# A change to a kernel

A Trainium2 kernel in raw Bass. Each change is traced through the code before it is run; then its result is given, and at the end why.

## The inputs

From the reference program:

~~~python
D_MODEL = 1024
BATCH = 1
SEQ = 512
DEPTH = 2
GRID_W = 64
CTX_LEN = 256
N_MIXERS = 2
N_A_LAYERS = (DEPTH + 1) // 2
N_B_LAYERS = DEPTH // 2
CHUNK = 64
EPS = 1e-6
N_MOD = 6
A_HEADS = 8
A_DK = D_MODEL // 16
A_DV = D_MODEL // 8
A_PROJ = 2 * A_HEADS * A_DK + 2 * A_HEADS * A_DV + 4 * A_HEADS
CONV_W = 5
B_HEADS = 8
B_DK = D_MODEL // B_HEADS
B_DV = D_MODEL // B_HEADS
B_PROJ = 2 * B_HEADS * B_DK + 2 * B_HEADS * B_DV
ROPE_BASE = 10000.0
N_EXPERTS = 16
EXPERT_FF = D_MODEL
CAPACITY_FACTOR = 2
DEPTH_2 = 1
MIX_WIDTH = D_MODEL
DA_HEADS = 4
DA_QK_DIM = 64
DA_V_DIM = 2 * DA_QK_DIM
DA_WIDTH = DA_HEADS * DA_V_DIM
GLA_HEADS = 4
GLA_V_DIM = 64
GLA_K_DIM = GLA_V_DIM // 2
GLA_WIDTH = GLA_HEADS * GLA_V_DIM
GLA_GATE_RANK = 16
GLA_GATE_NORM = 16.0
GLA_CHUNK = 64
POOL_WINDOWS = (2, 4, 8, 16)
POOL_GROUPS = 4
POOL_WIDTH = MIX_WIDTH - DA_WIDTH - GLA_WIDTH
POOL_GROUP_DIM = POOL_WIDTH // POOL_GROUPS
DA_Q_COLS = DA_HEADS * 2 * DA_QK_DIM
DA_V_COLS = DA_WIDTH
def setup_inputs(seed=0):
    out = dict(first_inputs(seed))
    for name, value in second_inputs(seed + 1).items():
        if name != "x":
            out[name + "_2"] = value
    return out
def setup_inputs(seed=0):
    import zlib
    import numpy as np
    out = dict(_drawn_inputs(seed))
    spreads = {}
    factors = {'norm_mix_g': 4.553,
     'norm_ffn_g': 4.888,
     'mlstm_conv_b': 8.0,
     'mlstm_igate_b': 8.0,
     'mlstm_head_norm_g': 5.833,
     'ret_group_norm_g': 8.0,
     'lambda_vecs_2': 5.166,
     'gla_gate_b_2': 5.596}
    for name, (base, spread) in spreads.items():
        noise = np.random.default_rng([zlib.crc32(name.encode()), seed]).standard_normal(out[name].shape)
        drawn = base * np.exp(spread * noise) if base else spread * noise
        out[name] = jnp.asarray(drawn.astype(out[name].dtype))
    for name, factor in factors.items():
        out[name] = (out[name] * factor).astype(out[name].dtype)
    return out
~~~

## The kernel

This version passes the check below. Parts that the changes do not touch are left out, as marked.

~~~python
from contextlib import ExitStack
import numpy as np
import concourse.bass as bass
from concourse import mybir
F32 = mybir.dt.float32
U32 = mybir.dt.uint32
ACT = mybir.ActivationFunctionType
ALU = mybir.AluOpType
AX_X = mybir.AxisListType.X
P = 128
D = 1024
KT = D // P
# ... lines 13 to 28 left out
GLA_HEADS, GLA_DK, GLA_DV, GLA_RANK, GLA_CHUNK = 4, 32, 64, 16, 64
# ... lines 30 to 44 left out
BOTH = ((0, LAT), (LAT, TOK))
LATENT = ((0, LAT),)
# ... lines 47 to 92 left out
    def squares(act, sig, c=None):
# ... lines 94 to 112 left out
class Feed:
    SLOTS = 4
    def __init__(self, nc, ctx, name, layers, slots=None):
        self.layers = layers
        self.first = [0]
        for w, _, _ in layers:
            self.first.append(self.first[-1] + w.shape[0])
# ... lines 120 to 123 left out
        self.sig = Signals(nc, name)
# ... lines 125 to 127 left out
    def place(self, g):
        layer = max(n for n in range(len(self.layers)) if self.first[n] <= g)
        return layer, g - self.first[layer]
    def chunks(self):
        return self.layers[self.at][0].shape[0]
    def slot(self, c):
        _, kt, cols = self.layers[self.at]
        return self.slots[:, (self.first[self.at] + c) % self.SLOTS, 0:kt * cols].rearrange("p (k n) -> p k n", k=kt)
    def fill(self, sp, free, limit=None):
        end = min(self.first[-1], self.first[self.at] + free + self.SLOTS, limit or self.first[-1])
# ... lines 138 to 143 left out
    def wait(self, eng, c):
        g = self.first[self.at] + c
# ... lines 146 to 154 left out
        self.K, self.dram, self.sig, self.parts = K, dram, sig, parts
        self.w = sb("ada_w", [P, KT, D])
        self.row = sb("ada_row", [P, D // 4])
        self.ps, self.ps_t = pb("ada_ps", [P, 512]), pb("ada_pst", [P, 512])
    def products(self, pe, n, landed):
        sig = self.sig
# ... lines 161 to 175 left out
        sig, K = self.sig, self.K
# ... lines 177 to 193 left out
class SideModulations(Modulations):
    PIECES = 4
    def __init__(self, nc, ctx, K, dram, sig, name, parts, room=None, blocks=None):
        sb = lambda n, s: ctx.enter_context(nc.sbuf_tensor(f"{name}_{n}", s, F32))
        self.K, self.dram, self.sig, self.parts = K, dram, sig, parts
# ... lines 199 to 201 left out
        self.bank = bank = ctx.enter_context(nc.psum_tensor(f"{name}_ada_ps", [P, 512], F32))
        self.ps, self.ps_t = bank[:, 0:256], bank[:, 256:512]
# ... lines 204 to 210 left out
        sig = self.sig
# ... lines 212 to 229 left out
class LateShift:
    CUTS = ((0, 4), (4, 6), (6, 8))
    def __init__(self, nc, K, dram, sixth, last):
        self.K, self.dram, self.sig, self.rooms = K, dram, Signals(nc, "late"), (sixth, last)
# ... lines 234 to 239 left out
    def borrow(self, row, bank):
        self.row, self.ps, self.ps_t = row, bank[:, 0:256], bank[:, 256:512]
    def tensor(self, pe):
        sig = self.sig
# ... lines 244 to 265 left out
def first_stage(nc, K, dram, prefetch):
    sig = Signals(nc, "first")
# ... lines 268 to 277 left out
                for n, (a, b) in enumerate(halves):
                    sp.dma_start(K.x[:, a:b], dram["x"][:, a:b]).then_inc(sig[f"x_{n}"], 16)
                sp.dma_start(K.ident[:], dram["ident"]).then_inc(sig["ident"], 16)
                for n, (a, b) in enumerate(halves):
                    sp.dma_start(mods.w[:, a:b], dram["ada_w"][0, 1][:, a:b]).then_inc(sig[f"w_{n}"], 16)
                prefetch(sp)
            @block.scalar
            def _(act):
                act.wait_ge(sig["vec"], 16)
                act.wait_ge(sig["cleared"], 1)
                for r, who in enumerate(("c", "c_ctx")):
                    ins = act.activation(K.cond[:, :, r], K.cols(who, KT), ACT.Silu)
                ins.then_inc(sig["cond"], 1)
                for k in range(KT):
                    if k % 4 == 0:
                        act.wait_ge(sig[f"x_{k // 4}"], 16)
                    act.activation(K.h[:, k], K.x[:, k], ACT.Square).then_inc(sig["squared"], 1)
                act.wait_ge(sig["summed"], 1)
                act.activation(K.sumsq[:], ps_q[:, 0:TOK], ACT.Copy).then_inc(sig["kept"], 1)
                act.wait_ge(sig["columns"], 1)
                act.activation(root, ps_c[:, 0:TT], ACT.Sqrt, bias=K.col("eps"), scale=1.0 / (32 * D)).then_inc(sig["root"], 1)
            @block.gpsimd
            def _(pool):
                pool.memset(K.ones[:], 1.0).then_inc(sig["ones"], 1)
            @block.tensor
            def _(pe):
                pe.wait_ge(sig["ones"], 1)
                for k in range(KT):
                    pe.wait_ge(sig["squared"], k + 1)
                    rows = slice(32 * (k % 4), 32 * (k % 4) + 32)
                    for a, b in BOTH:
                        mm = pe.matmul(ps_q[rows, a:b], K.ones[:, 0:32], K.h[:, k, a:b], start=(k < 4), stop=(k >= 4),
                                       skip_group_check=True)
                mm.then_inc(sig["summed"], 1)
                pe.wait_ge(sig["kept"], 1)
                for t in range(TT):
                    mm = pe.matmul(ps_c[:, t:t + 1], K.sumsq[:, t * P:(t + 1) * P], K.ones[:, 0:1], start=True, stop=True)
                mm.then_inc(sig["columns"], 1)
                pe.wait_ge(sig["cond"], 1)
                pe.wait_ge(sig["ident"], 16)
                mods.products(pe, 0, lambda k: pe.wait_ge(sig[f"w_{k // 4}"], 16) if k % 4 == 0 else None)
            @block.vector
            def _(dve):
                dve.memset(K.cond[:], 0.0).then_inc(sig["cleared"], 1)
                dve.wait_ge(sig["vec"], 16)
                dve.wait_ge(sig["root"], 1)
                dve.reciprocal(root, root)
                mods.evacuate(dve, 0)
    sig.release()
def seven(nc, K, dram, name, feed, rhs, sums, evacuate, make=True, by_token=False, mods=(), room=None, on_scalar=None,
          after=None, beside=None, limit=None, norm=None):
    _, kt, cols = feed.layers[feed.at]
    pair = by_token or cols == P
    half, hk = rhs.shape[2] // 2, kt // 2
    width = cols if pair else cols // 2
    groups = feed.chunks() // (2 if pair else 1)
    per = half // P if by_token else 1
    items = [(g, t) for g in range(groups) for t in range(per)]
    N = width if by_token else half
    sig = Signals(nc, name)
    beside = beside or {}
    T1, T2, T3, T4 = sums
    B = lambda j, i: rhs[:, j * hk:(j + 1) * hk, i * half:(i + 1) * half]
    def A(g, i, j):
        if pair:
            return feed.slot(2 * g + i)[:, j * hk:(j + 1) * hk, 0:width]
        return feed.slot(g)[:, j * hk:(j + 1) * hk, i * width:(i + 1) * width]
    def arrived(eng, g):
        for c in ((2 * g, 2 * g + 1) if pair else (g,)):
            feed.wait(eng, c)
    FIRST, LATER = (1, 2, 5, 6, 7, 3, 4), (1, 6, 5, 7, 2, 3, 4)
    order = lambda c: FIRST if c == 0 else LATER
    made = lambda c, p: 7 * c + order(c).index(p) + 1
    piece_at = ((1, 5, 9, 13), (21, 25, 29, 33)) if by_token else ((1, 3, 5, 8), (15, 17, 19, 22))
    piece_after = {divmod(at, 7): 4 * n + p for n in range(len(mods)) for p, at in enumerate(piece_at[n])}
    turned_in = {(3 * n + 2 if by_token else 2 * n + 1): n for n in range(len(mods))}
    with ExitStack() as ctx:
        S = ctx.enter_context(nc.sbuf_tensor(f"{name}_s", [P, 2, 3, hk, width], F32))
        keep = ctx.enter_context(nc.sbuf_tensor(f"{name}_keep", [P, 4, N], F32))
        first, fifth, U, V = (keep[:, n] for n in range(4))
# ... lines 358 to 363 stand in the diff
                norm.late.borrow(side.row, side.bank)
        with nc.Block() as block:
            @block.sync
            def _(sp):
                if "sync" in beside:
                    beside["sync"](sp, sig)
                feed.fill(sp, 0, limit)
                if side:
                    side.load(sp, 0)
                for c, (g, t) in enumerate(items):
                    if "sync_with" in beside:
                        beside["sync_with"](sp, c, lambda: sp.wait_ge(sig["product"], 7 * c))
                    for at in range(7):
                        m = piece_after.get((c, at))
                        if m is not None and m + 1 < 4 * len(mods):
                            side.load(sp, m + 1)
                    if t == per - 1 and feed.asked < (limit or feed.first[-1]):
                        sp.wait_ge(sig["product"], 7 * (c + 1))
                        feed.fill(sp, (g + 1) * (2 if pair else 1), limit)
            @block.gpsimd
            def _(pool):
                if "gpsimd" in beside:
                    beside["gpsimd"](pool, sig)
            @block.tensor
            def _(pe):
                if "tensor" in beside:
                    beside["tensor"](pe, sig)
                if norm:
                    norm.tensor(pe)
                for c, (g, t) in enumerate(items):
                    s1, s2, s4 = (S[:, g % 2, n] for n in range(3))
                    plan = {1: (0, A(g, 0, 0), B(0, 0), True), 6: (3, s2, T2, True), 5: (1, s1, T1, True),
                            7: (2, A(g, 1, 0), T3, True), 2: (0, A(g, 0, 1), B(1, 0), False),
                            3: (1, s4, B(1, 1), False), 4: (2, A(g, 1, 1), T4, False)}
                    for at, p in enumerate(order(c)):
                        b, w, x, begin = plan[p]
                        if p == 1:
                            arrived(pe, g)
                            if c >= 2:
                                pe.wait_ge(sig["c11"], c - 1)
                        elif p == 6:
                            pe.wait_ge(sig["s"], 4 * g + 3)
                            if make:
                                pe.wait_ge(sig["t"], 2)
                            if c >= 1:
                                pe.wait_ge(sig["u"], 2 * c - 1)
                        elif p == 5:
                            pe.wait_ge(sig["s"], 4 * g + 1)
                            if make:
                                pe.wait_ge(sig["t"], 1)
                            if c >= 2:
                                pe.wait_ge(sig["c12"], c - 1)
                        elif p == 7:
                            pe.wait_ge(sig["s"], 4 * g + 2)
                            if make:
# ... lines 419 to 425 stand in the diff
                            pe.wait_ge(sig["kept"], 2 * c + 2)
                        elif p == 4:
                            if make:
                                pe.wait_ge(sig["t"], 4)
                            pe.wait_ge(sig["c22"], c + 1)
                        for k in range(hk):
# ... lines 432 to 438 stand in the diff
                            side.piece(pe, piece_after[c, at])
                        if at == 5 and c in turned_in:
                            side.turn(pe, turned_in[c])
            @block.scalar
            def _(act):
                if norm:
                    norm.scalar(act)
                for c, (g, t) in enumerate(items):
                    act.wait_ge(sig["product"], made(c, 1))
                    if c >= 1:
                        act.wait_ge(sig["u"], 2 * c - 1)
                    act.activation(first, bank(c, 0), ACT.Copy).then_inc(sig["kept"], 1)
                    act.wait_ge(sig["product"], made(c, 5))
                    if c >= 1:
                        act.wait_ge(sig["u"], 2 * c)
                    act.activation(fifth, bank(c, 1), ACT.Copy).then_inc(sig["kept"], 1)
                    if on_scalar:
                        act.wait_ge(sig["product"], made(c, 2))
                        on_scalar(act, 2 * c, 0, half, bank(c, 0)).then_inc(sig["c11"], 1)
                    if "scalar" in beside:
                        beside["scalar"](act, sig, c)
            @block.vector
            def _(dve):
                step = Steps(dve, sig["dve"])
                def weight_sums(g):
                    arrived(dve, g)
                    if g >= 2:
                        dve.wait_ge(sig["product"], 7 * per * (g - 1))
                    s1, s2, s4 = (S[:, g % 2, n] for n in range(3))
                    dve.tensor_tensor(s1, A(g, 1, 0), A(g, 1, 1), ALU.add).then_inc(sig["s"], 1)
                    dve.tensor_tensor(A(g, 1, 0), A(g, 0, 0), A(g, 1, 0), ALU.subtract).then_inc(sig["s"], 1)
                    dve.wait_ge(sig["s"], 4 * g + 1)
                    dve.tensor_tensor(s2, s1, A(g, 0, 0), ALU.subtract).then_inc(sig["s"], 1)
                    dve.wait_ge(sig["s"], 4 * g + 3)
                    dve.tensor_tensor(s4, A(g, 0, 1), s2, ALU.subtract).then_inc(sig["s"], 1)
                if norm:
                    norm.vector(dve)
                    weight_sums(0)
                    norm.wait(dve, KT - 1)
                if make:
                    dve.tensor_tensor(T1, B(0, 1), B(0, 0), ALU.subtract).then_inc(sig["t"], 1)
                if not norm:
                    weight_sums(0)
                if make:
                    dve.wait_ge(sig["t"], 1)
                    dve.tensor_tensor(T2, B(1, 1), T1, ALU.subtract).then_inc(sig["t"], 1)
                    dve.tensor_tensor(T3, B(1, 1), B(0, 1), ALU.subtract).then_inc(sig["t"], 1)
                    dve.wait_ge(sig["t"], 2)
                    dve.tensor_tensor(T4, B(1, 0), T2, ALU.subtract).then_inc(sig["t"], 1)
                if "vector" in beside:
                    beside["vector"](dve, sig)
                for c, (g, t) in enumerate(items):
                    m = 2 * c
                    if by_token:
                        quads = {(0, 0): (t, 2 * g), (0, 1): (t + per, 2 * g), (1, 0): (t, 2 * g + 1), (1, 1): (t + per, 2 * g + 1)}
                    put = lambda i, k, psum, extra: (
                        evacuate(dve, step, *quads[i, k], psum, extra) if by_token else
                        evacuate(dve, step, m + i, k * half, (k + 1) * half, psum, extra))
                    dve.wait_ge(sig["product"], made(c, 6))
                    dve.wait_ge(sig["kept"], 2 * c + 1)
                    if c >= 1:
                        dve.wait_ge(sig["c21"], c)
                    dve.tensor_tensor(U, bank(c, 3), first, ALU.add).then_inc(sig["u"], 1)
                    dve.wait_ge(sig["kept"], 2 * c + 2)
                    dve.wait_ge(sig["u"], 2 * c + 1)
                    if c >= 1:
                        dve.wait_ge(sig["c22"], c)
                    dve.tensor_tensor(V, U, fifth, ALU.add).then_inc(sig["u"], 1)
                    dve.wait_ge(sig["u"], 2 * c + 2)
                    dve.wait_ge(sig["product"], made(c, 7))
                    put(1, 1, bank(c, 2), V).then_inc(sig["c22"], 1)
                    if c in turned_in:
                        side.keep_row(dve, turned_in[c])
                    if t == 0 and g + 1 < groups:
# ... lines 513 to 519 stand in the diff
                        side.finish(dve, turned_in[c])
                    dve.wait_ge(sig["product"], made(c, 4))
                    put(1, 0, bank(c, 2), U).then_inc(sig["c21"], 1)
                    if after:
                        after(dve, sig, c)
    feed.done()
    sig.release()
def four_sums(*rooms):
    out = []
    for room, n, half in rooms:
        for i in range(n):
            out.append(room[:, i * 4 * half:(i + 1) * 4 * half].rearrange("p (k t) -> p k t", k=4))
    return out
def tails(K):
    return [t[:, k:k + 4, LAT:TOK] for t in (K.x, K.h) for k in (0, 4)]
def silu_behind(out, width):
    def first(act, n, a, b, psum):
        return act.activation(out[:, n, a:b], psum, ACT.Silu)
    def others(act, sig, c):
        act.wait_ge(sig["c12"], c + 1)
        act.activation(out[:, 2 * c, width // 2:width], out[:, 2 * c, width // 2:width], ACT.Silu)
        act.wait_ge(sig["c21"], c + 1)
        act.activation(out[:, 2 * c + 1, 0:width], out[:, 2 * c + 1, 0:width], ACT.Silu)
    return first, others
def add_into(out):
    return lambda dve, step, n, a, b, psum, extra: plus(dve, out[:, n, a:b], psum, extra)
def plus(dve, out, psum, extra):
    if extra is None:
        return dve.tensor_copy(out, psum)
    return dve.tensor_tensor(out, psum, extra, ALU.add)
class Norm:
    def __init__(self, K, segments, gain, shift, given=False, late=None):
        self.K, self.segments, self.gain, self.shift, self.given, self.late = K, segments, gain, shift, given, late
        self.tiles = segments[-1][1] // P
    def begin(self, nc, ctx, sig, name, ps, columns):
        self.sig, self.ps, self.columns = sig, ps, columns
        sb = lambda n, s: ctx.enter_context(nc.sbuf_tensor(f"{name}_{n}", s, F32))
        self.root = sb("norm_root", [P, TT])
        self.diag = self.K.sumsq[:].rearrange("p (t i) -> p t i", i=P)
    def wait(self, eng, k):
        eng.wait_ge(self.sig["normed"], k + 1)
    def tensor(self, pe):
        K, sig = self.K, self.sig
        if not self.given:
            for t in range(self.tiles):
                mm = pe.matmul(self.columns[:, t:t + 1], K.sumsq[:, t * P:(t + 1) * P], K.ones[:, 0:1], start=True, stop=True)
            mm.then_inc(sig["norm_summed"], 1)
        pe.wait_ge(sig["norm_diag"], 1)
        for a, b in self.segments:
            mm = pe.matmul(self.ps[:, a:b], K.ones[:], self.K.sumsq[:, a:b], start=True, stop=True)
        mm.then_inc(sig["norm_spread"], 1)
        if self.late:
            self.late.tensor(pe)
    def scalar(self, act, meanwhile=None):
        K, sig = self.K, self.sig
        if not self.given:
            act.wait_ge(sig["norm_summed"], 1)
            act.activation(self.root[:, 0:self.tiles], self.columns[:, 0:self.tiles], ACT.Sqrt, bias=K.col("eps"),
                           scale=1.0 / D).then_inc(sig["norm_root"], 1)
        if meanwhile:
            meanwhile()
        if self.late:
            act.wait_ge(self.late.sig["made"], 1)
        if self.shift:
            for k in range(KT):
                act.wait_ge(sig["scaled"], k + 1)
                for r, (a, b) in enumerate(self.segments):
                    ins = act.activation(K.h[:, k, a:b], K.h[:, k, a:b], ACT.Identity, bias=self.shift(r, k))
                ins.then_inc(sig["normed"], 1)
    def vector(self, dve):
        K, sig, n = self.K, self.sig, self.tiles
        inverse = K.total[:, 0:n, 0]
        if not self.given:
            inverse = self.root[:, 0:n]
            dve.wait_ge(sig["norm_root"], 1)
            dve.reciprocal(inverse, inverse).then_inc(sig["norm_inverse"], 1)
            dve.wait_ge(sig["norm_inverse"], 1)
        dve.tensor_tensor(self.diag[:, 0:n], K.ident[:].unsqueeze(1).to_broadcast([P, n, P]),
                          inverse.unsqueeze(2).to_broadcast([P, n, P]), ALU.mult).then_inc(sig["norm_diag"], 1)
        dve.wait_ge(sig["norm_spread"], 1)
# ... lines 600 to 608 left out
class DoubleNorm:
    def __init__(self, K, once):
        self.K, self.once = K, once
    def begin(self, nc, ctx, sig, name, ps, columns):
        self.sig, self.ps = sig, ps
# ... lines 614 to 624 left out
        K, sig = self.K, self.sig
# ... lines 626 to 630 left out
        K, sig = self.K, self.sig
# ... lines 632 to 647 left out
def modulated_norm(K, layer, part, segments, given=False, late=None):
    return Norm(K, segments, lambda r, k: K.gain[:, layer, part, r, k, :],
                lambda r, k: K.mod[:, layer, r, 3 * part * KT + k, :], given, late)
# ... lines 651 to 682 left out
    sig = Signals(nc, name)
# ... lines 684 to 879 left out
        self.sig = Signals(nc, f"moe{layer}")
# ... lines 881 to 922 left out
def experts_stage(nc, K, dram, layer, segments, W):
# ... lines 924 to 934 left out
    with ExitStack() as ctx:
# ... lines 936 to 941 left out
        sig = W.sig
# ... lines 943 to 956 left out
        with ExitStack() as sub:
# ... lines 958 to 995 left out
            BANKS, DOWN_BANKS = 7, (2 * DOWN, 2 * DOWN + 1)
            bank = lambda u: (6 + u) % BANKS
# ... lines 998 to 1002 left out
            with nc.Block() as block:
# ... lines 1004 to 1028 left out
                def _(pe):
# ... lines 1030 to 1042 left out
                    def spread_result(batch, result, which, place, begin, done):
                        r = units[batch[0]][0]
                        groups = range(streams[r][2] // GROUP, streams[r][3] // GROUP)
                        for g in groups:
                            for u in batch:
                                dt = units[u][1]
                                quad = slice(32 * (dt // 2), 32 * (dt // 2) + 32)
                                mm = pe.matmul(ps[:, place(u), 0:span(u)], result[quad, g, (dt % 2) * P:(dt % 2 + 1) * P],
                                               onehot[quad, which, g, 0:span(u)], start=(begin and g == groups[0]),
# ... lines 1052 to 1054 left out
                    def add_last(batch):
# ... lines 1056 to 1058 left out
                        spread_result(batch, last_y, LAST % 2, bank, True, "turned")
# ... lines 1060 to 1155 left out
                def _(dve):
# ... lines 1157 to 1201 left out
                    for e in range(EXPERTS):
# ... lines 1203 to 1220 left out
                        elif e == LATE:
# ... lines 1222 to 1224 left out
                        elif e < LATE:
# ... lines 1226 to 1237 left out
                    for u in range(len(units)):
# ... lines 1239 to 1241 left out
                        add(u, bank(u)).then_inc(sig["summed"], 1)
# ... lines 1243 to 1260 left out
    ps = ctx.enter_context(nc.psum_tensor("gates_ps", [P, 1024], F32))
# ... lines 1262 to 1343 left out
def mlstm_values(nc, K, dram, feed, qk, v, o, gate_rows, gate_tok, gate_w, gate_w_landed, chunks, o_slots):
# ... lines 1345 to 1347 left out
    sig = Signals(nc, "v")
# ... lines 1349 to 1353 left out
    with ExitStack() as ctx:
# ... lines 1355 to 1357 left out
        ps = ctx.enter_context(nc.psum_tensor("v_ps", [P, 3, 512], F32))
        product = lambda u: ps[:, u % BUFFERS].rearrange("p (m n) -> p m n", m=2)
        with nc.Block() as block:
            @block.sync
            def _(sp):
                sp.dma_start(chunks["mask"][:], dram["mask"]).then_inc(chunks["sig"]["mask"], 16)
                feed.fill(sp, 0, feed.first[feed.at + 1])
# ... lines 1365 to 1432 left out
def convolve(K, qk, conv, dve, sig, c, before=0):
# ... lines 1434 to 1457 left out
    sig = chunks["sig"]
# ... lines 1459 to 1470 left out
    sig, E = chunks["sig"], chunks["E"]
# ... lines 1472 to 1478 left out
    sig, W = chunks["sig"], chunks["W"]
# ... lines 1480 to 1483 left out
def mlstm_attention(nc, K, dram, qk, v, o, gate_room, gate_tok, feed, o_slots, chunks):
    sig, E, W, decay = (chunks[n] for n in ("sig", "E", "W", "decay"))
# ... lines 1486 to 1489 left out
    with ExitStack() as ctx:
# ... lines 1491 to 1516 left out
        with nc.Block() as block:
            @block.sync
            def _(sp):
# ... lines 1520 to 1529 left out
                for c in range(2):
                    sp.wait_ge(sig["o_made"], 4 * (c + 3))
                    feed.fill(sp, 0, feed.first[feed.at] + c + 1)
# ... lines 1533 to 1641 left out
            def _(act):
                def first(h, q):
# ... lines 1644 to 1647 left out
                    ins.then_inc(sig["first"], 1)
# ... lines 1649 to 1672 left out
                for h in range(HEADS + 1):
# ... lines 1674 to 1678 left out
                    if h < HEADS:
                        first(h, 0)
# ... lines 1681 to 1686 left out
                    if h < HEADS:
                        first(h, 1)
# ... lines 1689 to 1694 left out
                    if h < HEADS:
                        first(h, 2)
# ... lines 1697 to 1702 left out
            def _(dve):
# ... lines 1704 to 1749 left out
                def second(h, q):
                    n = unit(h, q)
                    dve.wait_ge(sig["r"], n + 1)
                    dve.wait_ge(sig["first"], n + 1)
                    for b in range(2):
                        yv = y[h][:, 2 * q + b]
                        ins = dve.scalar_tensor_tensor(yv, out(n)[:, b, 1, 0:DV], r[:, n % 2, b, 1:2], yv, ALU.mult, ALU.add)
                    ins.then_inc(sig["normed"], 1)
# ... lines 1758 to 1772 left out
                for h in range(HEADS + 3):
                    if h >= 3:
                        scale_y(h - 3)
                    if h < HEADS:
                        invert(h, 0)
                        second(h, 0)
# ... lines 1779 to 1786 left out
                    if h < HEADS:
                        second(h, 1)
# ... lines 1789 to 1796 left out
                    if h < HEADS:
                        second(h, 2)
# ... lines 1799 to 1833 left out
def mlstm_projections(nc, K, dram, feed, qk, v, o, gate_room, gate_w, gate_w_landed):
    with ExitStack() as ctx:
# ... lines 1836 to 1842 left out
        with ExitStack() as early:
# ... lines 1844 to 1858 left out
            def convolve_now(dve, sig, c):
                if c == 0:
                    dve.wait_ge(sig["padded"], 1)
                if c < ROUNDS - 1:
                    for quad in ("c11", "c12", "c21", "c22"):
# ... lines 1864 to 1869 left out
            seven(nc, K, dram, "qk", feed, K.h, halves, evacuate, mods=[(0, 2), (0, 3)], after=convolve_now,
                  norm=modulated_norm(K, 0, 0, BOTH, given=True, late=late),
                  beside={"scalar": silu, "vector": clear, "sync": load_gates})
            late.sig.release()
class Rope:
# ... lines 1875 to 1913 left out
    def turn_q(self, q):
        def work(dve, sig, c):
# ... lines 1916 to 1919 left out
            elif c < 3:
# ... lines 1921 to 1923 left out
def retention_layer(nc, K, dram, W):
    SCALE = DV ** -0.5
    NL, NC = 7 * P, 5 * P
    with ExitStack() as ctx:
# ... lines 1928 to 1936 left out
        seven(nc, K, dram, "rk", feed, K.h, halves, add_into(k),
              norm=modulated_norm(K, 1, 0, BOTH, given=True))
# ... lines 1939 to 1942 left out
        with ExitStack() as sub:
# ... lines 1944 to 1946 left out
            first, others = silu_behind(g, LAT)
            seven(nc, K, dram, "rg", feed, latents, tails(K), add_into(g), make=False, on_scalar=first, after=rope.turn_q(q),
                  beside={"gpsimd": rope.load_q(q), "scalar": others}, limit=feed.first[4] + 2)
        sig = Signals(nc, "ret")
# ... lines 1951 to 2099 left out
def hybrid_tables(nc, ctx, dram, mixed):
    sb = lambda n, s: ctx.enter_context(nc.sbuf_tensor(f"hyt_{n}", s, F32))
    NB = 5 * P
# ... lines 2103 to 2121 left out
def hybrid_mixers(nc, K, dram, feed, f, v, mixed, T, sig):
    H, C, PAD = DA_HEADS, GLA_CHUNK, 16
    N, W, NB = LAT // C, GLA_HEADS * GLA_DV, 5 * P
    units = [(h, i) for h in range(H) for i in (range(LT) if h < H - 1 else reversed(range(LT)))]
    NUM = len(units)
    with ExitStack() as ctx:
# ... lines 2128 to 2134 left out
        b, to_end, decay = sb("b", [P, LAT]), sb("to_end", [P, LAT]), sb("decay", [P, N])
        ua, ub = sb("ua", [P, 2, PAD + LAT]), sb("ub", [P, 2, PAD + LAT])
        ps = ctx.enter_context(nc.psum_tensor("hym_ps", [P, 8, 512], F32))
# ... lines 2138 to 2149 left out
        with nc.Block() as block:
            @block.sync
            def _(sp):
# ... lines 2153 to 2159 left out
                for c in range(3):
                    if feed.asked < feed.first[-1]:
# ... lines 2162 to 2164 left out
            def _(pe):
# ... lines 2166 to 2221 left out
                def linear_scores(h):
                    if h == 1:
                        pe.wait_ge(sig["k_tok"], 1)
                    elif h >= 2:
# ... lines 2226 to 2239 left out
                def pool_product(t):
# ... lines 2241 to 2243 left out
                    pe.wait_ge(sig["grown"], N - 1 + t)
# ... lines 2245 to 2328 left out
                for u in range(NUM + 2):
# ... lines 2330 to 2333 left out
                    elif u == 4:
                        turn_k()
                    elif u == 5:
                        linear_scores(1)
                    elif u == 6:
                        linear_scores(3)
                    elif u < 10:
                        outer(2 * (u - 7) + 1)
                    elif u == 10:
                        outer(7)
                    elif u == 11:
                        pool_product(1)
                    elif u == 12:
# ... lines 2347 to 2351 left out
                    elif u == 4:
                        linear_scores(0)
                    elif u == 5:
                        linear_scores(2)
                    elif u < 10:
                        outer(2 * (u - 6))
                    elif u == 10:
                        pool_product(0)
                    elif u == 11:
                        linear_mix(0)
                    elif u == 14:
# ... lines 2363 to 2495 left out
            def _(dve):
# ... lines 2497 to 2502 left out
                def decays():
                    step(dve.tensor_tensor_scan(b[:], T["keep"][:], z[:], 0.0, ALU.mult, ALU.add))
                    dve.tensor_tensor(by_chunk(to_end), by_chunk(b)[:, :, C - 1:C].to_broadcast([P, N, C]), by_chunk(b),
# ... lines 2506 to 2516 left out
                def grow(n):
                    dve.wait_ge(sig["outer"], n + 1)
                    dve.tensor_tensor(grown[:, n % 2], ps[:, (n + 1) % 2, 0:W], T["heads"][:], ALU.mult).then_inc(sig["grown"], 1)
                    if n + 1 < N:
# ... lines 2521 to 2557 left out
                for u, (h, i) in enumerate(units):
# ... lines 2559 to 2572 left out
                    elif u == 1:
                        decays()
                    elif u == 3:
# ... lines 2576 to 2578 left out
                    elif u == 4:
                        mask(0)
                    elif u == 5:
                        mask(1)
                        mask(2)
                    elif u == 6:
                        mask(3)
                        grow(0)
                    elif 7 <= u < 10:
                        grow(2 * (u - 7) + 1)
                        grow(2 * (u - 6))
                    elif u == 10:
                        grow(7)
                        dve.sem_inc(sig["states"], 1)
                    elif u == 13:
# ... lines 2594 to 2633 left out
def hybrid_block(nc, K, dram, out):
# ... lines 2635 to 2640 left out
    with ExitStack() as ctx:
# ... lines 2642 to 2646 left out
        sig = Signals(nc, "hym")
# ... lines 2648 to 2651 left out
        seven(nc, K, dram, "hin", feed, latents, tails(K), add_into(f), after=finish_x, norm=DoubleNorm(K, once),
# ... lines 2653 to 2659 left out
    with ExitStack() as ctx:
        feed = Feed(nc, ctx, "feed_f", [(dram["ffn_gate"], KT, CHUNK_COLS), (dram["ffn_up"], KT, CHUNK_COLS),
                                        (dram["ffn_down"], FT, P)])
        ff = ctx.enter_context(nc.sbuf_tensor("ff", [P, FT, LAT], F32))
        product = ctx.enter_context(nc.sbuf_tensor("ff_product", [P, 4, LAT // 2], F32))
        first, others = silu_behind(ff, LAT)
        seven(nc, K, dram, "ffg", feed, latents, tails(K), add_into(ff), on_scalar=first, beside={"scalar": others},
              norm=Norm(K, LATENT, lambda r, k: K.col("ffn_norm_g", k), None))
# ... lines 2668 to 2689 left out
def program(nc, dram, out):
    with ExitStack() as ctx:
        K = Kept(nc, ctx)
        with nc.sbuf_tensor("room0", [P, sum(MLSTM_ROOMS)], F32) as room:
            W = Experts(nc, K, dram, 0, room[:], 13)
            mlstm_layer(nc, K, dram, W)
            experts_stage(nc, K, dram, 0, BOTH, W)
        with nc.sbuf_tensor("room1", [P, sum(RETENTION_ROOMS)], F32) as room:
            W = Experts(nc, K, dram, 1, room[:], 15)
# ... lines 2699 to 2837 left out
~~~

## The check

Each version is built for the chip and then run in the instruction-level simulator with its race detector on. The run must end, and the outputs must be finite and agree with the reference within bounds. A version can fail by a data race, a semaphore race, a deadlock, NaN or inf, wrong values, a read of memory that it has not written, or a refusal by the build. The simulator fills memory that was never written with NaN and refuses most reads of bytes that still belong to an earlier tile.

## Change 1, to the kernel above

~~~diff
--- before.py
+++ after.py
@@ -358,6 +358,8 @@
         ps = ctx.enter_context(nc.psum_tensor(f"{name}_ps", [P, 7, 512], F32))
         side = SideModulations(nc, ctx, K, dram, sig, name, mods, room) if mods else None
         bank = lambda c, n: ps[:, 6 if n == 3 else 3 * (c % 2) + n, 0:N]
+        apart = isinstance(norm, Norm) and norm.given
+        second = lambda c: ps[:, 5, 0:N] if apart and c == 0 else bank(c, 0)
         if norm:
             norm.begin(nc, ctx, sig, name, ps[:, 3:5].rearrange("p b n -> p (b n)"), ps[:, 5])
             if isinstance(norm, Norm) and norm.late:
@@ -419,7 +421,7 @@
                                 pe.wait_ge(sig["t"], 3)
                             if c >= 2:
                                 pe.wait_ge(sig["c21"], c - 1)
-                        elif p == 2:
+                        elif p == 2 and not (apart and c == 0):
                             pe.wait_ge(sig["kept"], 2 * c + 1)
                         elif p == 3:
                             pe.wait_ge(sig["s"], 4 * g + 4)
@@ -432,7 +434,8 @@
                             if norm and c == 0 and p in (1, 2):
                                 norm.wait(pe, k if p == 1 else hk + k)
                             lhs, mov = (x[:, k, t * P:(t + 1) * P], w[:, k]) if by_token else (w[:, k], x[:, k])
-                            mm = pe.matmul(bank(c, b), lhs, mov, start=(begin and k == 0), stop=(k == hk - 1),
+                            mm = pe.matmul(second(c) if p == 2 else bank(c, b), lhs, mov,
+                                           start=((begin or p == 2 and apart and c == 0) and k == 0), stop=(k == hk - 1),
                                            skip_group_check=True)
                         mm.then_inc(sig["product"], 1)
                         if (c, at) in piece_after:
@@ -513,7 +516,7 @@
                         weight_sums(g + 1)
                     if not on_scalar:
                         dve.wait_ge(sig["product"], made(c, 2))
-                        put(0, 0, bank(c, 0), None).then_inc(sig["c11"], 1)
+                        put(0, 0, second(c), first if apart and c == 0 else None).then_inc(sig["c11"], 1)
                     dve.wait_ge(sig["product"], made(c, 3))
                     put(0, 1, bank(c, 1), U).then_inc(sig["c12"], 1)
                     if c in turned_in:
~~~

### Trace

1. Hunks in order.
 - Hunk 1 adds `apart` (a `Norm` with `given`) and `second(c)`: PSUM bank 5 for c = 0 when apart, otherwise `bank(c, 0)`.
 - Hunk 2 drops the PE wait `kept >= 2c+1` before product 2 for c = 0.
 - Hunk 3 sends product 2 to `second(c)`, with `start=True` at k = 0 for c = 0.
 - Hunk 4 makes DVE form quadrant (0,0) at c = 0 from bank 5 plus `first`, then increments `c11`.

2. Affected calls: "qk" and "rk" both pass `modulated_norm(..., given=True)`. "hin" uses `DoubleNorm`, and "ffg" has `given` False, so both keep the old path. "rk" has no mods, no `after` and no `on_scalar`, so its printed schedule is the cleanest to trace. It is not by token, so per = 1 and g = c.

3. Is bank 5 free at the start? `norm.begin` hands `ps[:, 3:5]` to the spread and `ps[:, 5]` to the columns. The columns are written only under `if not self.given`, so bank 5 has no printed user when given. At c = 0 the products use banks 0, 1, 2 and 6. The first use is free.

4. Arithmetic at c = 0. Before, bank 0 held P1, ACT copied it into `first`, and P2 was then added onto bank 0. Now bank 5 holds P2 alone: `begin` is False for p = 2, but the added term gives start at k = 0, which clears that bank's bits. `plus` adds `first` = P1, so the sum is P1+P2 as before. DVE has one PSUM input and one SBUF input, which is legal. `first` is complete because DVE waited `kept >= 1` earlier. The `elif` falls through for p = 2 without matching another branch, and removing the wait cannot block anything.

5. Dropped wait: it protected ACT's copy of bank 0 from P2. P2 now goes to bank 5, and bank 0 is next written at c = 2, p = 1. ACT's read is ordered through `u` and the later waits. This place is sound.

6. Who writes bank 5 next? `bank(1, 2)` = 3·1+2 = 5, for products 7 and 4 of c = 1. PE order at c = 1 is 1, 6, 5, 7, 2, 3, 4. Its waits up to p = 7 are:
 - end of c = 0: `s >= 4`, `kept >= 2`, `t >= 4`, `c22 >= 1`;
 - p = 1: arrival only, since `c11` is waited only for c >= 2;
 - p = 6: `s >= 7`, `t >= 2`, `u >= 1`;
 - p = 5: `s >= 5`, `t >= 1`;
 - p = 7: `s >= 6`, `t >= 3`; `c21` only for c >= 2.
 
 DVE at c = 0 issues U (u = 1), V (u = 2), put(1,1) (c22 = 1), weight_sums(1) (s = 5, 6, 7, 8), and only then waits product 2 and runs `put(0, 0, second(c), first ...)`, which raises `c11` to 1. Every value PE needs (c22 = 1, s = 7, u = 1) is reached before that put is issued. No wait covers the read of bank 5, so P7 of c = 1 may write the bank while DVE reads it. The Trainium skill's PSUM page says a TensorE write with a VectorE access on one bank and quadrant is a collision that the hardware does not arbitrate. This hazard was absent before, as bank 5 had no reader at c = 0.

7. Is `first` still held? ACT at c = 1 waits `product >= made(1,1)` = 8 and `u >= 1`, then overwrites `first`. Formerly `first` was read only by U, which `u >= 1` covers. Now put(0,0) at c = 0 reads it too. Product 8 implies c22 = 1 through p = 4, but not c11 = 1. DVE still has four weight sums ahead of put(0,0), so ACT can write `first` before or during the read. That is a second unordered pair, in SBUF. Should ACT get there first, the value would be wrong as well.

8. Later trips: at c = 2, p = 1 waits `c11 >= 1`, and p = 7 waits `c21 >= 1`, which follows c11 on DVE. Only the c = 0 to c = 1 handover is open. In "qk" a side piece falls at (1,1); whether it waits on DVE is in left-out lines. "rk" has no piece, and its faults stand alone, as does the `first` hazard in "qk", where product 8 precedes that piece.

9. Weighing: there is no deadlock, illegal operand or unwritten read. Two missing orderings remain: ACT's rewrite of `first` and PE's write of bank 5, each against the moved put(0,0). The race detector should report one of them, most likely `first` in "qk", before any value comparison. Forecast: data race.

Verdict before the run: it fails with a data race (chance of passing: 4 in 100).

### Result

The version failed with a data race.

~~~text
RaceCondition: Single-core race (core 0)
WRITE(qk_keep) without proper synchronization with prior op READ(qk_keep) which is DVE instruction #47, but this WRITE is only synchronized with DVE instructions through #42.
Prior Instruction I-636 : DVE TensorTensor wait:S[qk_product]>=2 out=[dt.float32@room0_set+2306:[[29024, 128], [1, 384]]] in=[dt.float32@qk_ps_set+2560:[[3584, 128], [1, 384]], dt.float32@qk_keep_set:[[1536, 128], [1, 384]]] op=AluOpType.add  update:S[qk_c11]++1
Current Instruction I-551 : ACT Activation wait:S[qk_u]>=1 out=[dt.float32@qk_keep_set:[[1536, 128], [1, 384]]] in=[dt.float32@qk_ps_set+1536:[[3584, 128], [1, 384]], 0, 1, 0] func=ActivationFunctionType.Copy  update:S[qk_kept]++1
~~~

## Trying a fix

Step 7 of the trace found it: DVE #47 is the moved put(0,0) reading `first` (`qk_keep`), and ACT's copy I-551 is ordered only through #42, put(1,1). Step 6's bank 5 handover is open too. Both need `c11 >= 1` at c = 1.

~~~diff
--- before.py
+++ after.py
@@ -422,4 +422,6 @@
                             if c >= 2:
                                 pe.wait_ge(sig["c21"], c - 1)
+                            if apart and c == 1:
+                                pe.wait_ge(sig["c11"], 1)
                         elif p == 2 and not (apart and c == 0):
                             pe.wait_ge(sig["kept"], 2 * c + 1)
@@ -451,4 +453,6 @@
                     if c >= 1:
                         act.wait_ge(sig["u"], 2 * c - 1)
+                    if apart and c == 1:
+                        act.wait_ge(sig["c11"], 1)
                     act.activation(first, bank(c, 0), ACT.Copy).then_inc(sig["kept"], 1)
                     act.wait_ge(sig["product"], made(c, 5))
~~~

`c11` rises when put(0,0) has read both bank 5 and `first`, so ACT's copy and product 7 of c = 1 now follow it. DVE reaches that put with product 2, `kept` and weights already filled, needing nothing from PE or ACT at c = 1, so no cycle appears. Later increments of `c11` follow the counted one on DVE. The remaining risk is a left-out user of bank 5 or another given norm in left-out lines. Chance of passing: 93 in 100.

The patched version passed the check.

The run confirms that both waits together satisfy the check; it was not run on a chip. The PE wait was never tested alone. The patch cures the fault, giving up at c = 1 the overlap of ACT's copy and product 7 with DVE's first quadrant. One place stays to mend: `on_scalar(act, 2 * c, 0, half, bank(c, 0))` would miss bank 5 if a call combined it with `apart`; no printed call does.

## Why change 1 failed

The deciding rule comes from the message and the code's waits: a writer on another engine must wait, directly or through a chain of waits, on the last reader's own increment or a later one that is ordered after that read has completed. Before the change U was the sole reader of `first`, so `u` was enough, and bank 5 had no reader at c = 0. A chip can be harmed too: the engines run independently, so the copy may replace P1 before or during the add, and the bank 5 overlap is an unarbitrated collision.

The trace in hindsight. Steps 6 and 7 decided it, and both hold when recounted. Step 6's bank 5 hazard is a second real fault that the message does not name; the patched version has a wait for it. Step 8 left open what a side piece waits for in left-out lines. The failing run settles that nothing there orders the `first` pair in "qk". It leaves open whether a piece would have ordered the bank 5 pair in that call, and the passing run does not settle that either, since it tried both waits together.

To carry over. When a change adds a later reader to a reused buffer or moves a result to another PSUM bank, find the next writer of each and check that its waits reach, directly or through other engines' waits, that reader's own increment or a later one ordered after it, not only the old reader's.
